# A change to a kernel

A Trainium2 kernel in raw Bass. Each change is traced through the code before it is run; then its result is given, and at the end why.

## The inputs

From the reference program:

~~~python
D_MODEL = 2048
BATCH = 1
SEQ = 256
DEPTH = 1
DEC_BATCH = 8
DEC_SEQ = 4
PAST_LEN = 256
PAGE_SIZE = 128
GDN_HEADS = 8
GDN_DK = 128
GDN_DV = 128
GDN_CONV = 4
GDN_CHUNK = 64
GDN_QK_W = GDN_HEADS * GDN_DK
GDN_V_W = GDN_HEADS * GDN_DV
DSA_HEADS = 8
DSA_KV_HEADS = 2
DSA_HEAD_DIM = 128
IDX_HEADS = 8
IDX_DIM = 64
IDX_SCALE = IDX_HEADS ** -0.5 * IDX_DIM ** -0.5
DSA_TOPK = 256
Q_BLOCK = 128
ROPE_THETA = 500000.0
ROPE_FRACTION = 4
D_FF = 5632
FFN_CONV = 3
NORM_EPS = 1e-6
kernel_name = "hybrid_gdn_dsa_convffn_decode_step"
~~~

The reference program's inputs, by name, type and shape:

~~~text
x_prompt: float32 [1, 256, 2048]
x_sample: float32 [8, 4, 2048]
c_prompt: float32 [1, 2048]
c_sample: float32 [8, 2048]
cache_k: float32 [1, 20, 128, 2, 128]
cache_v: float32 [1, 20, 128, 2, 128]
cache_idx_k: float32 [1, 20, 128, 64]
page_table: int32 [8, 2]
state_gdn: float32 [1, 8, 8, 128, 128]
state_gdn_conv: float32 [1, 8, 3, 3072]
state_ffn_conv: float32 [1, 8, 2, 11264]
w_ada: float32 [1, 2048, 12288]
b_ada: float32 [1, 12288]
g_norm1: float32 [1, 2048]
w_in: float32 [1, 2048, 10328]
w_gdn_conv: float32 [1, 4, 3072]
a_log: float32 [1, 8]
dt_bias: float32 [1, 8]
g_gdn_norm: float32 [1, 128]
w_gdn_out: float32 [1, 1024, 2048]
w_dsa_out: float32 [1, 1024, 2048]
w_o: float32 [1, 2048, 2048]
g_norm2: float32 [1, 2048]
w_up: float32 [1, 2048, 11264]
w_ffn_conv: float32 [1, 3, 11264]
b_ffn_conv: float32 [1, 11264]
w_down: float32 [1, 5632, 2048]
g_final: float32 [2048]
~~~

## The kernel

This version passes the check below. Parts that the changes do not touch are left out, as marked.

~~~python
from contextlib import ExitStack
import numpy as np
import concourse.bass as bass
from concourse import mybir
P = 128
D_MODEL, SEQ, DB, TS = 2048, 256, 8, 4
PAGE, PAST, NPOOL = 128, 256, 20
H, DK, CONV = 8, 128, 4
QH, KV, HD = 8, 2, 128
IH, ID = 8, 64
D_FF, FCONV = 5632, 3
ROPE_THETA, EPS = 500000.0, 1e-6
# ... lines 13 to 27 left out
LC, BL = 5, 32
# ... lines 29 to 166 left out
def constants():
# ... lines 168 to 175 left out
    c["lev"] = lev[:, LC:]
    c["levc"] = np.concatenate([lev[q:q + BL, :LC, q:q + BL] for q in range(0, P, BL)])
    c["idc"] = np.concatenate([np.eye(BL)] * (P // BL)).astype(f)
    c["own"] = np.repeat(np.eye(P // BL), BL, axis=0).astype(f)
# ... lines 180 to 225 left out
CONST_SIZE = {"ident": P, "ones": P, "folds": TB * NCP, "fold1": NCP, "eps": 1, "nhalf": 1, "one": 1, "neg": P, "lev": (LV - LC) * P, "levc": LC * BL, "idc": BL, "own": P // BL, "neg_s": P, "lev_s": 2 * P, "pnm": NS,
# ... lines 227 to 230 left out
def decoder_step(nc, A, O):
# ... lines 232 to 235 left out
    with ctx:
# ... lines 237 to 248 left out
        cv, off = {}, 0
        for name, size in CONST_SIZE.items():
# ... lines 251 to 253 left out
            cv[name] = consts[:, off:off + size]
            off += size
        ident, ones = cv["ident"], cv["ones"]
        lev = cv["lev"].rearrange("p (l i) -> p l i", l=LV - LC)
        levc = cv["levc"].rearrange("p (l i) -> p l i", l=LC)
        back = cv["back"].rearrange("p (r m n) -> p r m n", r=2, m=2)
        lev_s = cv["lev_s"].rearrange("p (l i) -> p l i", l=2)
        rope = cv["rope"].rearrange("p (m n) -> p m n", m=4)
        causal = cv["causal"].rearrange("p (c k) -> p c k", c=2)
        causal_s, sel, eps_c, one_c = cv["causal_s"], cv["sel"], cv["eps"], cv["one"]
# ... lines 264 to 292 left out
        og = Place(qkv_at).take("og", [P, 2 * H, N], f32r)
# ... lines 294 to 359 left out
        sq = np_.take("sq", [P, 2, N])
# ... lines 361 to 367 left out
        bt = gp.take("bt", [P, 2, 4, P])
        btc = Place(gp.at).take("btc", [P, LC, 4, BL])
        tt = gp.take("tt", [P, 8, P])
        dec = Place(gp.at).take("dec", [P, 4, P])
        x_p = gp.take("x_p", [P, 4, P])
        x_c = x_p[:, 0, :].rearrange("p (c n) -> p c n", c=4)
        kend = gp.take("kend", [P, 4, P])
# ... lines 375 to 386 left out
        u_t = gq.take("u_t", [P, 2, P])
# ... lines 388 to 391 left out
        st_p = gq.take("st_p", [P, 2, P])
        st_fin = gq.take("st_fin", [P, 2, P])
        r_1 = gq.take("r_1", [P, 2, P])
        ttc = gq.take("ttc", [P, 8, BL])
        b_c = r_1[:, 0, :].rearrange("p (c n) -> p c n", c=4)
# ... lines 397 to 416 left out
        nv = [nv_0[:, 0, :], nv_0[:, 1, :], nv_1[:, 0, :], nv_1[:, 1, :]]
# ... lines 418 to 425 left out
        ssq = sm.take("ssq", [P, 4])
# ... lines 427 to 440 left out
        fa = Place(qkv_at)
        act_hi = fa.take("act_hi", [P, 4 * FC, N], f32r)
        act_lo = fa.take("act_lo", [P, 4 * FC, N], f32r)
        assert fa.at <= dsa_at
        fp = Place(dsa_at)
        y_g = fp.take("y_g", [P, CT, N])
        y_v = fp.take("y_v", [P, CT, N])
        ftl = fp.take("ftl", [P, 2 * FT, HI_F])
        fpt = fp.take("fpt", [P, 2 * FT, FCONV - 1])
        assert fp.at <= rows_at
        fh = Place(np_.at)
        hcx = fh.take("hcx", [P, 2 * FT, NS])
        htmp = Place(ht_at).take("htmp", [P, 2 * FT, DB])
        for q_ in (pl, gq, tp, fh):
            assert q_.at <= nc.sbuf_usable_end, (q_.at, nc.sbuf_usable_end)
        bank = [ctx.enter_context(nc.psum_tensor(f"bank{i}", [P, 512], f32)) for i in range(8)]
        hs_p = bank[2][:, :].rearrange("p (k n) -> p k n", k=KT)
        def sem(name):
            return ctx.enter_context(nc.semaphore(name))
        raw_in = [sem(f"raw_in{i}") for i in range(RAW)]
        raw_free = [sem(f"raw_free{i}") for i in range(RAW)]
        hi_ready = sem("hi_ready")
        lo_ready = sem("lo_ready")
        ring_free = sem("ring_free")
        cond_cp = sem("cond_cp")
        cond_done = sem("cond_done")
        grp_free = [sem(f"grp_free{i}") for i in range(4)]
        act_in = sem("act_in")
        const_in, out_done = sem("const_in"), sem("out_done")
        x_back = [sem("x_back0"), sem("x_back1")]
        c_ready = sem("c_ready")
        sq_ready, sq_used, ssq_ready, rs_ready = sem("sq_ready"), sem("sq_used"), sem("ssq_ready"), sem("rs_ready")
        xr_ready, sq_sum = sem("xr_ready"), sem("sq_sum")
        h_t, h_hi_ready, h_lo_ready = sem("h_t"), sem("h_hi_ready"), sem("h_lo_ready")
        hs_t, hs_hi, hs_lo = sem("hs_t"), sem("hs_hi"), sem("hs_lo")
        conv_w, conv_y, conv_used = sem("conv_w"), sem("conv_y"), sem("conv_used")
# ... lines 477 to 483 stand in the diff
        g_pe = lambda u, what: len(g_steps) * u + g_steps.index(what) + 1
        q_steps = ["kt", "vt", "x0", "dt0", "x1", "dt1", "kss", "", "", "", "kt2", "u", "oc", "ss"] + 7 * [""] + ["ot"]
        q_pe = lambda s, what, n=0: len(q_steps) * s + q_steps.index(what) + 1 + n
        ada_free, pd_done, mix_part, mix_cast = sem("ada_free"), sem("pd_done"), sem("mix_part"), sem("mix_cast")
        X = {n: sem("dsa_" + n) for n in (
            "load raw rot rotb rotd v l8 iwt iwd sw idx rel acc iqm sidx srel ssc newk ikl kvl vt vtd clr qm "
            "s m p pn pt ptm pts o on ot end").split()}
        g_sig, mix_done = sem("g_sig"), sem("mix_done")
        x_done = sem("x_done")
        tap_done, y_done, sil_done = sem("tap_done"), sem("y_done"), sem("sil_done")
        act_done, act_hi_done, act_ready, down_done = sem("act_done"), sem("act_hi_done"), sem("act_ready"), sem("down_done")
        hist_z = sem("hist_z")
        y_ready, parked, bias_done = sem("y_ready"), sem("parked"), sem("bias_done")
        early_done, early_in = sem("early_done"), [sem(f"early_in{i}") for i in range(RAW_E)]
        E_BANK = (0, 2, 6)
        used = [0] * 4
        gbase = {}
        for name, groups, sets in (("in", N_IN, 2), ("go", KT // CT, 4), ("wo", KT // CT, 3),
                                   ("up0", 16, 2), ("dn0", 8, 2), ("up1", 16, 2), ("dn1", 8, 2), ("up2", 12, 2), ("dn2", 8, 2)):
            gbase[name] = list(used)
            for s_ in range(sets):
                used[(s_ + (name in ("go", "wo"))) % sets] += (groups - s_ + sets - 1) // sets
        def grp(name, sets, g, i=0, per=0):
            if name in ("go", "wo"):
                return (g + 1) % sets, gbase[name][(g + 1) % sets] + g // sets
            return g % sets, gbase[name][g % sets] + g // sets + i * (per // sets)
        stretches, uses = [], [0] * RAW
        for first, end, size in ((0, BASE["in"], RAW), (BASE["in"], BASE["in"] + 4 * N_IN, RAW_I), (BASE["mix"], BASE["mix"] + NFILL, RAW_M), (BASE["go"], NSLOTS, RAW)):
            stretches.append((first, end, size, list(uses)))
            for s_ in range(end - first):
                uses[s_ % size] += 1
        def raw_at(name, j, i=0, per=0):
            if name == "early":
                return j % RAW_E, j // RAW_E
            s_ = BASE[name] + j
            first, _, size, before = next(t for t in stretches if t[0] <= s_ < t[1])
# ... lines 520 to 555 left out
        def turned_tiles(m):
            n = TURNED[m]
            if n == 0:
                return ikk[0:ID, :].unsqueeze(1), 1
# ... lines 560 to 568 left out
        SMALL = slice(ID, ID + P)
# ... lines 570 to 573 left out
        def _(sp):
# ... lines 575 to 601 left out
            def gather_kv(k):
# ... lines 603 to 605 left out
                sp.dma_start(v_c[:, b, g, :],
                              A["cv"][ds(pid, 1), :, :].rearrange("s p n -> (s p) n")).then_inc(X["kvl"], 16)
# ... lines 608 to 618 left out
            for n, (first, end, size, before) in enumerate(stretches):
                if n == 0:
                    for what in FIRST:
# ... lines 622 to 626 left out
                        if what in (("ada1", 2), ("ada1", 4)):
                            k0, done = (0, x_back[0]) if what[1] == 2 else (KT // 2, x_back[1])
                            sp.dma_start(x[:, k0:k0 + KT // 2, :].rearrange("p k n -> p (k n)"),
                                         A["x"][:, k0 * N:(k0 + KT // 2) * N]).then_inc(done, 16)
# ... lines 631 to 693 left out
            sp.wait_ge(G["spout"], 16 * NPAIR)
# ... lines 695 to 697 left out
        def _(pool):
# ... lines 699 to 703 left out
            def lo(name, j, i=0, per=0):
# ... lines 705 to 707 left out
                cols = SMALL if small(name, j) else slice(0, CT * P)
# ... lines 709 to 717 left out
            def root_of_mean(out, sums, done):
# ... lines 719 to 721 left out
                nc.gpsimd.tensor_tensor(out, out, cv["nhalf"].to_broadcast(out.shape), ALU.pow).then_inc(done, 1)
            for p in range(NPOS):
                if pair_at(p) and pair_at(p)[0] and pair_at(p)[1] == 3:
                    pool.wait_ge(G["rs"], pair_at(p)[0])
                    root_of_mean(rsq[:, :], ssq[:, :], G["root"])
                if quad_at(p) and quad_at(p)[1] == 15:
                    pool.wait_ge(Q["rs"], quad_at(p)[0] + 1)
                    root_of_mean(rsq_s[:, :], ssq_s[:, :], Q["root"])
# ... lines 730 to 732 left out
                if p == NPOS - NTAIL + 1:
                    pool.wait_ge(G["rs"], NPAIR)
                    root_of_mean(rsq[:, :], ssq[:, :], G["root"])
# ... lines 736 to 740 left out
        def _(act):
# ... lines 742 to 766 left out
            def squares_of(n, i, s_, tile_done=None, before=0):
# ... lines 768 to 770 left out
                A_(sq[:, s_, :], x[:, ds(i * 2 + s_, 1), :].rearrange("p k n -> p (k n)"),
# ... lines 772 to 791 left out
            def tiles_round():
                for k in range(KT):
                    if k in (0, 4):
                        act.wait_ge(hs_t, 5 + k // 4)
                        ks = slice(0, 4) if k == 0 else slice(4, KT)
# ... lines 797 to 859 left out
            def first_squares(m):
                for t in (0, 4):
                    A_(sqp_2[m][:, t:t + 4, :], qkv[:, 8 * m + t:8 * m + t + 4, 0:SEQ], ACT.Square)
                A_(sqs[:, 8 * m:8 * m + 8, :], qkv[:, 8 * m:8 * m + 8, SEQ:], ACT.Square).then_inc(G["sq"], 1)
            def first_norms():
                act.wait_ge(G["ssq"], 4)
# ... lines 866 to 869 left out
                A_(tb[:, T_C, :], ln_t[:, 1, :], ACT.Exp, scale=-0.5).then_inc(G["ln"], 1)
# ... lines 871 to 957 left out
            for n in range(1, N_IN + 1):
# ... lines 959 to 997 left out
                if n in (4, 5):
                    for s_ in range(4):
                        m = 8 * (n - 4) + 2 * s_
                        relu_unit(m)
                        relu_unit(m + 1)
                        if s_ < 3:
                            hi_in(j + 1 + s_)
                        if s_ == 0 and n - 1 in TURNED:
                            turn_copy(n - 1)
                    continue
                if 0 <= u < UNITS:
                    probs(u)
                hi_in(j + 1)
                if n - 1 in TURNED:
                    turn_copy(n - 1)
                if KV <= u < UNITS:
                    probs_t(u)
                hi_in(j + 2)
                if n == 7:
                    for s_ in range(2):
                        act.wait_ge(X["sidx"], s_ + 1)
                        A_(rel_s[:, s_, :], bank[6 + s_][:, 0:L_S], ACT.Relu).then_inc(X["srel"], 1)
                if n == U_0:
                    act.wait_ge(X["clr"], 1)
                    act.dma_start(ccx[:, :, 0:HI_S], A["gdn_hist"].rearrange("p (t n) -> p t n", t=QKV_T)).then_inc(const_in, 16)
                if N_QKV <= n - 1 < N_IN - 1:
                    silu_tiles(n - 1)
                hi_in(j + 3)
                if n == N_IN - 4:
                    act.wait_ge(G["rq"], 1)
                    state_load(0, 0)
                    state_load(0, 1)
                if n == N_IN - 4:
                    early_gates()
                if n in (N_IN - 4, N_IN - 3):
                    first_squares(n - N_IN + 4)
                if n == N_IN - 1:
                    first_norms()
            def pair_norm(u):
                act.wait_ge(G["o"], u + 1)
                unused = [r_1[:, 0, :], r_1[:, 1, :], st_p[:, 0, :], st_p[:, 1, :]]
                for ch in range(4):
                    A_(unused[ch], o_t[:, ch, :], ACT.Square, scale=t_p(T_C, u, ch), accum_out=ssq[:, ch:ch + 1])
                act.drain()
                act.sem_inc(G["rs"], 1)
            def pair_store(u):
                act.dma_start(O["state_p"][2 * u:2 * u + 2, :, :].rearrange("h p n -> p h n"), st_fin[:, :, :]).then_inc(G["spout"], 16)
            def pair_round(u):
                act.wait_ge(G["og"], u + 1)
                A_(og[:, 2 * u:2 * u + 2, 0:SEQ], z[:, 2 * u:2 * u + 2, 0:SEQ], ACT.Copy).then_inc(G["oh"], 1)
            def pair_act(u, k):
# ... lines 1049 to 1054 stand in the diff
                    if l == 0:
                        act.wait_ge(G["bt"], 3 * u + 2)
                    if l < LC:
                        A_(x_p[:, 0, :], bank[3][:, 0:4 * BL], ACT.Copy).then_inc(G["xs"], 1)
                    elif l == LC:
                        for q in HALVES:
                            qs = slice(q, q + P // 2)
                            last = A_(x_p[qs, :, qs], bank[3][qs, :].rearrange("p (c n) -> p c n", c=4)[:, :, qs], ACT.Copy)
                        last.then_inc(G["xs"], 1)
                    else:
                        A_(x_p[:, :, :].rearrange("p c n -> p (c n)"), bank[3][:, :], ACT.Copy).then_inc(G["xs"], 1)
                if k in (16, 19):
# ... lines 1067 to 1074 stand in the diff
                    pair_round(u - 1)
            def quad_act(s, k):
                if k == 0:
                    act.wait_ge(Q["e"], s + 1)
                    A_(e_s[:, :], e_s[:, :], ACT.Exp).then_inc(Q["dec"], 1)
                if k == 1 and s:
                    act.wait_ge(sout[1], 32)
                    state_load(s, 1)
                if k in (2, 4):
                    act.wait_ge(Q["pe"], q_pe(s, f"x{k // 2 - 1}"))
                    A_(x_s[:, :], bank[7][:, 2 * P:3 * P], ACT.Copy).then_inc(Q["xs"], 1)
                if k == 11:
                    act.wait_ge(Q["pe"], q_pe(s, "u"))
                    A_(u_s[:, :], bank[7][:, 0:P], ACT.Copy).then_inc(Q["us"], 1)
                if k == 13:
                    act.wait_ge(Q["o"], s + 1)
                    A_(junk[:, :], o_s[:, :], ACT.Square, scale=t_q(T_C, s), accum_out=ssq_s[:, :])
                    act.drain()
                    act.sem_inc(Q["rs"], 1)
                if k == 14 and s == 0:
                    quad_tiles(1)
                if k in (15, 17, 19, 21):
                    state_store(s, (k - 15) // 2)
                if k in (16, 18):
                    act.wait_ge(sout[k // 2 - 8], 16 * (2 * s + 1))
                    state_load(s, 2 + k // 2 - 8)
                if k == 20 and s == 0:
                    act.wait_ge(sout[0], 32)
                    state_load(1, 0)
            def gate_tiles(j):
                what, m, _ = D_GROUPS[D_LAST[j]]
                if what == "ds":
                    return
                wait_fill(act, j)
                to = pd if what == "gd" else sg
                for c in range(CT):
                    last = A_(to[:, CT * m + c, :], bank[c][:, 0:N], ACT.Sigmoid)
                last.then_inc(g_sig, 1)
            quad_tiles(0)
            for p in range(NPOS):
# ... lines 1115 to 1118 left out
                if quad_at(p - 1) and quad_at(p - 1)[1] == QST - 1:
                    s = quad_at(p - 1)[0]
                    act.wait_ge(Q["og"], s + 1)
                    A_(og[:, 4 * s:4 * s + 4, SEQ:], z[:, 4 * s:4 * s + 4, SEQ:], ACT.Copy).then_inc(Q["oh"], 1)
                if p == NPOS - NTAIL:
                    pair_norm(NPAIR - 1)
# ... lines 1125 to 1226 left out
        def _(dve):
# ... lines 1228 to 1235 left out
            def cond_bias(n):
# ... lines 1237 to 1239 left out
                T_(ada[:, k:k + CT, :], bank[4 + q][:, CT * P:CT * P + CT * NCP].rearrange("p (c n) -> p c n", c=CT)[:, :, 0:NC],
                   vec[:, V_BADA + k:V_BADA + k + CT].unsqueeze(2).to_broadcast([P, CT, NC]), ALU.add).then_inc(bias_done, 1)
                if q:
                    dve.drain()
                    STT(amul[:, k - KT:k - KT + CT, :], ada[:, k:k + CT, :], 1.0,
                        vec[:, V_G1 + k - KT:V_G1 + k - KT + CT].unsqueeze(2).to_broadcast([P, CT, NC]), ALU.add, ALU.mult).then_inc(h_t, 1)
# ... lines 1246 to 1251 left out
            def scale_x(q):
                xq = x[:, 4 * q:4 * q + 4, :]
                T_(xq, xq, bank[7][:, 0:N].unsqueeze(1).to_broadcast([P, 4, N]), ALU.mult).then_inc(xr_ready, 1)
# ... lines 1255 to 1260 left out
            of_b = lambda a: a.unsqueeze(2).to_broadcast([P, 4, TS, DB])
            def samples(b):
                k = slice(4 * b, 4 * b + 4)
# ... lines 1264 to 1267 left out
            def lo_samples(b):
                k = slice(4 * b, 4 * b + 4)
# ... lines 1270 to 1308 left out
            of_b16 = lambda a: a.unsqueeze(2).to_broadcast([P, KT, TS, DB])
            def second_scale():
                STT(amul[:, :, :], ada[:, 4 * KT:5 * KT, :], 1.0, vec[:, V_G2:V_G2 + KT].unsqueeze(2).to_broadcast([P, KT, NC]), ALU.add, ALU.mult)
                dve.drain()
            def second_samples(ks, count):
                T_(hs_p[:, ks, :], hs[:, ks, :], bank[7][:, SEQ:N].unsqueeze(1).to_broadcast([P, count, NS]), ALU.mult)
                dve.drain()
                sh = ada[:, 3 * KT + ks.start:3 * KT + ks.stop, 1:NC].unsqueeze(2).to_broadcast([P, count, TS, DB])
# ... lines 1317 to 1324 left out
            def second_norm():
                ka, kb = slice(0, 4), slice(4, KT)
# ... lines 1327 to 1347 left out
            bc4 = lambda a, s: a.to_broadcast(s)
            def cos_part(n):
# ... lines 1350 to 1353 left out
                pr = slice(0, tiles.shape[0])
# ... lines 1355 to 1362 left out
            def sin_part(n):
# ... lines 1364 to 1366 left out
                pr = slice(0, turn_end(m))
# ... lines 1368 to 1374 left out
            def rows_part():
# ... lines 1376 to 1394 left out
                T_(rows[:, 3, SEQ:].rearrange("p (t b) -> p t b", b=DB), rows[:, 0, SEQ:].rearrange("p (t b) -> p t b", b=DB),
                   rows[:, 0, N - DB:N].unsqueeze(1).to_broadcast([H, TS, DB]), ALU.subtract).then_inc(row_dve, 1)
# ... lines 1397 to 1407 left out
            def iqm_half(u):
                pr = slice(ID * u, ID * (u + 1))
# ... lines 1410 to 1424 left out
            def prompt_rounds(r0, r1):
                for r in range(r0, r1):
                    take_eight(r, sets[0:2])
            def sample_rounds(r0, r1):
                for r in range(r0, r1):
# ... lines 1430 to 1463 left out
            def scores_part(u):
                dve.wait_ge(X["s"], u + 1)
                if u < KV:
# ... lines 1467 to 1474 left out
                    T_(pn[:, :].rearrange("p (t b) -> p t b", b=DB), s_s[:, PAST:].unsqueeze(2).to_broadcast([P, TS, DB]),
                       cv["pnm"].rearrange("p (t b) -> p t b", b=DB), ALU.mult)
# ... lines 1477 to 1495 left out
            def out_part(u):
# ... lines 1497 to 1507 left out
                dve.sem_inc(X["on"], 1)
            def keep_part(u):
                dve.wait_ge(X["ot"], u + 1)
# ... lines 1511 to 1524 left out
            def history():
                dve.wait_ge(const_in, 80)
                h0, h1, h2 = (ccx[:, :, m * DB:(m + 1) * DB] for m in range(CONV - 1))
                wq = lambda w_: vec[:, V_WC + w_ * QKV_T:V_WC + (w_ + 1) * QKV_T].unsqueeze(2).to_broadcast([P, QKV_T, DB])
# ... lines 1529 to 1562 left out
            def sample_rows():
                dve.wait_ge(row_act, 2)
                for m in range(4):
                    T_(rows_q[:, m, :, :], rows[:, m, SEQ:].unsqueeze(1).to_broadcast([H, H, NS]),
                       sel[0:H, :].unsqueeze(2).to_broadcast([H, H, NS]), ALU.mult)
# ... lines 1568 to 1570 left out
                dve.sem_inc(G["rq"], 1)
            def head_rows(u):
                for hh in range(2):
                    last = S_(rows_m[:, hh, :], rows[:, 0, 0:SEQ], sel[0:H, 2 * u + hh:2 * u + hh + 1], None, ALU.mult)
                last.then_inc(G["rowm"], 1)
            def first_tables():
                dve.wait_ge(G["tr"], 1)
# ... lines 1578 to 1583 left out
                for s in range(2):
                    S_(fb[:, s, :], cv["bcol"], t_q(T_F, s), None, ALU.mult)
                dve.drain()
            def last_tables():
                dve.wait_ge(G["ln"], 1)
# ... lines 1589 to 1596 left out
            for g in range(2):
                for c in range(DB // 2):
                    T_(lhs8[:, g, :].rearrange("p (c h t b) -> p c h t b", c=DB // 2, h=hg_, b=2)[:, c, :, :, :],
                       sm_iw[:, SEQ:].rearrange("p (t c b) -> p c t b", c=DB // 2, b=2)[:, c, :, :].unsqueeze(1).to_broadcast([H + IH, hg_, TS, 2]),
                       ident[0:H + IH, H + 4 * g:H + 4 * g + 4].unsqueeze(2).unsqueeze(3).to_broadcast([H + IH, hg_, TS, 2]), ALU.mult)
# ... lines 1602 to 1617 left out
            for hg in range(2):
                S_(wsel[:, hg, :].rearrange("p (c h n) -> p c h n", h=hg_, n=DB),
                   cv["tsel"].rearrange("p (c n) -> p c n", n=DB).unsqueeze(2).to_broadcast([P, P // NS, hg_, DB]),
# ... lines 1621 to 1635 left out
            for u in range(2):
                pr = slice(ID * u, ID * (u + 1))
# ... lines 1638 to 1699 left out
            def mix_bias(g):
                t = 2 * KT + CT * TB * g
                qc = lambda a: a.rearrange("p (q c) n -> p q c n", c=CT)
                dve.wait_ge(cond_done, 2 * KT // CT + g + 1)
                T_(qc(ada[:, t:t + CT * TB, :]),
                   bank[7][:, TURN_COL:TURN_COL + CT * TB * NCP].rearrange("p (c q n) -> p q c n", c=CT, q=TB)[:, :, :, 0:NC],
                   qc(vec[:, V_BADA + t:V_BADA + t + CT * TB].unsqueeze(2).to_broadcast([P, CT * TB, NC])), ALU.add).then_inc(ada_free, 1)
            def gated_sparse(j):
                what, m, _ = D_GROUPS[D_LAST[j]]
                if what != "ds":
                    return
                wait_fill(dve, j)
                dve.wait_ge(g_sig, m + 1)
                for c in range(CT):
                    last = T_(pd[:, CT * m + c, :], bank[c][:, 0:N], pd[:, CT * m + c, :], ALU.mult)
                last.then_inc(pd_done, 1)
            def pair_scale(u):
                dve.wait_ge(G["root"], u + 1)
                for ch in range(4):
                    S_(o_t[:, ch, :], o_t[:, ch, :], rsq[:, ch:ch + 1], t_p(T_C, u, ch), ALU.mult, ALU.mult)
                dve.drain()
                dve.sem_inc(G["on"], 1)
            def pair_gate(u):
                dve.wait_ge(G["ot"], u + 1)
                for hh in range(2):
                    h = 2 * u + hh
                    last = STT(z[:, h, 0:SEQ], bank[5][:, hh * SEQ:(hh + 1) * SEQ], vec[:, V_GN:V_GN + 1], z[:, h, 0:SEQ], ALU.mult, ALU.mult)
                last.then_inc(G["og"], 1)
            def pair_lo(u):
                dve.wait_ge(G["oh"], u + 1)
                T_(og[:, H + 2 * u:H + 2 * u + 2, 0:SEQ], z[:, 2 * u:2 * u + 2, 0:SEQ],
                   og[:, 2 * u:2 * u + 2, 0:SEQ].bitcast(f32), ALU.subtract).then_inc(G["ol"], 1)
            ch4 = lambda a: a.rearrange("p (c n) -> p c n", c=4)
            def level_mask(l):
                T_(bt[:, l % 2, :, :], ch4(bank[6][:, :]), lev[:, l - LC, :].unsqueeze(1).to_broadcast([P, 4, P]), ALU.mult).then_inc(G["bt"], 1)
            def small_masks():
                for q in range(0, P, BL):
                    CP(b_c[q:q + BL, :, :], ch4(bank[6][q:q + BL, :])[:, :, q:q + BL])
                dve.drain()
# ... lines 1739 to 1746 stand in the diff
                    for ch in range(4):
                        last = STT(dec[:, ch, :], bank[3][:, ch * P:(ch + 1) * P], t_p(T_GC, u, ch), cv["neg"], ALU.subtract, ALU.min)
                    last.then_inc(G["e"], 1)
                    dve.wait_ge(G["pe"], g_pe(u, "kt"))
                    for ch in range(4):
                        last = S_(kend[:, ch, :], bank[4][:, ch * P:(ch + 1) * P], t_p(T_F, u, ch), None, ALU.mult)
                    last.then_inc(G["kend"], 1)
                    d0 = tb[:, T_D, 0:2 * H].rearrange("p (c h) -> p h c", c=2)[:, 2 * u:2 * u + 2, :]
                    for m in range(2):
                        last = T_(ttc[:, 4 * m:4 * m + 4, :].rearrange("p (h c) n -> p h c n", h=2),
                                  cv["idc"].unsqueeze(1).unsqueeze(1).to_broadcast([P, 2, 2, BL]),
                                  d0.unsqueeze(3).to_broadcast([P, 2, 2, BL]), ALU.mult)
                    last.then_inc(G["t"], 1)
                    dve.wait_ge(G["dec"], u + 1)
                    T_(bank[6][:, :], bank[6][:, :], dec[:, :, :].rearrange("p c n -> p (c n)"), ALU.mult)
                    dve.drain()
                    small_masks()
                if k == 1:
                    dve.wait_ge(G["pe"], g_pe(u, "vt"))
                    for ch in range(4):
                        last = S_(nv[ch], bank[4][:, ch * P:(ch + 1) * P], t_p(T_N, u, ch), None, ALU.mult)
                    last.then_inc(G["nv"], 1)
                    T_(qkd[:, :, :].rearrange("p c n -> p (c n)"), bank[5][:, :], dec[:, :, :].rearrange("p c n -> p (c n)"), ALU.mult)
                    level_mask(LC)
                if k == 4:
                    level_mask(LC + 1)
                if k in range(3, 3 + 2 * LV, 2):
                    l = (k - 3) // 2
                    dve.wait_ge(G["pe"], g_pe(u, f"dt{l}"))
                    for q in HALVES if l == LC else ():
                        qs = slice(q, q + P // 2)
                        for m in range(2):
                            tv = tt[qs, 4 * m:4 * m + 4, qs]
                            last = T_(tv, tv, ch4(bank[4 + m][qs, :])[:, :, qs], ALU.subtract)
                    for m in range(0 if l == LC else 2 if l < LC else 1):
                        t_m, w_ = (ttc, 4 * BL) if l < LC else (tt, 4 * P)
                        tv = t_m[:, 4 * m:4 * m + 4, :].rearrange("p c n -> p (c n)")
                        last = T_(tv, tv, bank[4 + m][:, 0:w_], ALU.subtract)
                    if l == LC - 1:
# ... lines 1786 to 1791 left out
                if k == 17:
                    dve.wait_ge(G["pe"], g_pe(u, "s1"))
                    CP(st_p[:, :, :].rearrange("p h n -> p (h n)"), bank[3][:, 0:2 * P]).then_inc(G["s1c"], 1)
                    for hh in range(2):
                        CP(o_t[:, 2 * hh, :], bank[4][:, 2 * hh * P:(2 * hh + 1) * P])
                if k == 18:
                    dve.wait_ge(G["pe"], g_pe(u, "ks"))
                    for hh in range(2):
                        last = STT(r_1[:, hh, :], bank[5][:, hh * P:(hh + 1) * P], t_p(T_NE, u, 2 * hh + 1), nv[2 * hh + 1],
                                   ALU.mult, ALU.add)
                    last.then_inc(G["r1"], 1)
                    for hh in range(2):
                        S_(o_t[:, 2 * hh + 1, :], bank[5][:, (2 + hh) * P:(3 + hh) * P], t_p(T_E, u, 2 * hh + 1), None, ALU.mult)
                if k == 20:
                    dve.wait_ge(G["pe"], g_pe(u, "s2"))
                    dve.drain()
                    if u:
                        dve.wait_ge(G["spout"], 16 * u)
                    for hh in range(2):
                        h = 2 * u + hh
                        STT(st_fin[:, hh, :], st_p[:, hh, :], eend[:, H * DB + H + h:H * DB + H + h + 1],
# ... lines 1813 to 1821 left out
            def quad_dve(s, k):
                col = lambda m: bank[7][:, m * P:(m + 1) * P]
                if k == 0:
                    dve.wait_ge(Q["pe"], q_pe(s, "kt"))
                    STT(e_s[:, :], col(0), t_q(T_GC, s), cv["neg_s"], ALU.subtract, ALU.min).then_inc(Q["e"], 1)
# ... lines 1827 to 1829 left out
                    T_(kmask[:, :, :], col(3).unsqueeze(1).to_broadcast([P, DB, P]), fb[:, s, :].unsqueeze(2).to_broadcast([P, DB, P]), ALU.mult)
                    dve.wait_ge(Q["dec"], s + 1)
# ... lines 1832 to 1834 left out
                    T_(bt_s[:, :, :], col(1).unsqueeze(1).to_broadcast([P, 2, P]), lev_s, ALU.mult).then_inc(Q["bt"], 1)
                if k == 1:
                    dve.wait_ge(Q["pe"], q_pe(s, "vt"))
                    S_(nv_s[:, :], col(0), t_q(T_N, s), None, ALU.mult).then_inc(Q["nv"], 1)
# ... lines 1839 to 1855 left out
                if k == 17:
                    dve.wait_ge(Q["root"], s + 1)
                    S_(o_s[:, :], o_s[:, :], rsq_s[:, :], t_q(T_C, s), ALU.mult, ALU.mult).then_inc(Q["on"], 1)
# ... lines 1859 to 1868 left out
                if k == 21:
                    dve.wait_ge(Q["pe"], q_pe(s, "ot"))
                    zs = z[:, 4 * s:4 * s + 4, SEQ:]
                    STT(zs, col(0).rearrange("p (h n) -> p h n", h=4), vec[:, V_GN:V_GN + 1], zs, ALU.mult, ALU.mult).then_inc(Q["og"], 1)
            dve.wait_ge(out_done, 16 * 5)
            for p in range(NPOS):
# ... lines 1875 to 1878 left out
                if quad_at(p - 1) and quad_at(p - 1)[1] == QST - 1:
                    s = quad_at(p - 1)[0]
                    dve.wait_ge(Q["oh"], s + 1)
                    T_(og[:, H + 4 * s:H + 4 * s + 4, SEQ:], z[:, 4 * s:4 * s + 4, SEQ:],
                       og[:, 4 * s:4 * s + 4, SEQ:].bitcast(f32), ALU.subtract).then_inc(Q["ol"], 1)
# ... lines 1884 to 1895 left out
            dve.wait_ge(G["spout"], 16 * NPAIR)
# ... lines 1897 to 1916 left out
            def residual(bs, t, gate_tile):
# ... lines 1918 to 1921 left out
                for c in range(CT):
                    gt, ps = row(ada[:, ds(gate_tile + (t + c), 1), :]), bank[2 * bs + c][:, SEQ:N]
                    T_(tb(ps), tb(ps), gt[:, 1:NC].unsqueeze(1).to_broadcast([P, TS, DB]), ALU.mult)
# ... lines 1925 to 1929 left out
            def gather_squares(n, g):
                dve.wait_ge(sq_ready, 4 + (n - 1) * KT + 2 * g + 2)
                if g == 0:
                    CP(sq_acc[:, :, :], sq[:, :, :]).then_inc(sq_sum, 1)
                else:
                    dve.wait_ge(sq_sum, 4 + (n - 1) * (KT // CT - 1) + g)
                    T_(sq_acc[:, :, :], sq_acc[:, :, :], sq[:, :, :], ALU.add).then_inc(sq_sum, 1)
# ... lines 1937 to 1940 left out
            wf = lambda w_: vec[:, V_WF + w_ * 2 * FT:V_WF + (w_ + 1) * 2 * FT].unsqueeze(2).to_broadcast([P, 2 * FT, DB])
# ... lines 1942 to 2019 left out
        def _(pe):
            MM = nc.tensor.matmul
            row = lambda a: a.rearrange("p k n -> p (k n)")
            def tr(out, in_, n):
# ... lines 2024 to 2055 left out
            def late_turn():
                pe.wait_ge(cond_cp, 2 * KT // CT + NA // AS + 5)
                for c in range(CT):
                    last = MM(bank[7][:, TURN_COL + c * TB * NCP:TURN_COL + (c + 1) * TB * NCP], cond_t[:, c * P:(c + 1) * P],
                              cv["folds"], start=True, stop=True)
                last.then_inc(cond_done, 1)
            def turn(n):
                pe.wait_ge(cond_cp, n + 3)
                for c in range(CT):
                    last = MM(bank[4 + n % 2][:, CT * P + c * NCP:CT * P + (c + 1) * NCP], cond_2[n % 2][:, c * P:(c + 1) * P],
                              cv["fold1"], start=True, stop=True)
# ... lines 2067 to 2115 left out
            def norm_part(n, s_):
                pe.wait_ge(sq_ready, 4 + (n - 1) * KT + s_ + 1)
                MM(bank[7][:, 0:N], ones, sq[:, s_ % 2, :], start=False, stop=(s_ == KT - 1)).then_inc(sq_used, 1)
# ... lines 2119 to 2155 left out
            def weights_t():
                pe.wait_ge(parked, N_EARLY)
                pe.wait_ge(X["l8"], 1)
                for c in range(2):
                    tr(bank[6][:, c * (H + IH):(c + 1) * (H + IH)], sm_iw[:, c * P:(c + 1) * P], H + IH)
# ... lines 2161 to 2164 left out
            def values_t():
                pe.wait_ge(X["v"], 1)
                pe.wait_ge(X["rotd"], 4)
                for c in range(2):
                    for m in range(KV):
                        tr(bank[4][:, (c * KV + m) * P:(c * KV + m + 1) * P], dsa[:, QH + KV + m, c * P:(c + 1) * P], P)
                for m in range(KV):
                    ins = tr(bank[5][0:NS, m * P:(m + 1) * P], dsa[:, QH + KV + m, SEQ:], P)
                ins.then_inc(X["vt"], 1)
            def index_unit(m):
# ... lines 2175 to 2180 left out
                pr = slice(ID * (h_ % 2), ID * (h_ % 2) + ID)
# ... lines 2182 to 2213 left out
            def unit_turn(u):
                pe.wait_ge(X["p"], u + 1)
                if u < KV:
                    pe.wait_ge(X["pn"], u + 1)
                    for g in range(2):
                        tr(bank[5][:, g * P:(g + 1) * P], s_s[:, g * P:(g + 1) * P], P)
                    ins = tr(bank[5][0:NS, 2 * P:3 * P], pn[:, :], P)
                else:
                    for c in range(3):
                        ins = tr(bank[5][:, c * P:(c + 1) * P], s_p[:, c * P:(c + 1) * P], P)
                ins.then_inc(X["pt"], 1)
            def unit_values(u):
                if u < KV:
                    pe.wait_ge(X["ptm"], u + 1)
                    pe.wait_ge(X["vtd"], 1)
                    rows_c = lambda c: slice(NS * c, NS * (c + 1))
# ... lines 2230 to 2245 left out
            def unit_back(u):
                pe.wait_ge(X["on"], u + 1)
# ... lines 2248 to 2253 left out
                else:
                    for c in range(2):
                        ins = tr(bank[7][:, c * P:(c + 1) * P], o_n[:, c, :], P)
                ins.then_inc(X["ot"], 1)
            def token_rows():
                pe.wait_ge(row_act, 2)
                pe.wait_ge(G["rq"], 1)
                pe.wait_ge(X["end"], UNITS)
                for m in range(4):
                    for c in range(2):
                        tr(bank[6][:, m * NT + c * H:m * NT + (c + 1) * H], rows[:, m, c * P:(c + 1) * P], H)
# ... lines 2265 to 2268 left out
                MM(bank[6][:, P + H * DB:P + H * DB + 2 * H], ones[0:H, :], em[:, :, :].rearrange("p c h -> p (c h)"),
                   start=True, stop=True).then_inc(G["tr"], 1)
            def token_sums(part):
                m, t = 1 - part // 2, H * (part // 2)
                pe.wait_ge(G["sq"], part // 2 + 1)
# ... lines 2274 to 2281 left out
                ins.then_inc(G["ssq"], 1)
# ... lines 2283 to 2325 left out
            def quad_read(s, k):
                return {0: (Q["bt"], s + 1), 1: (Q["nv"], s + 1), 2: (Q["xs"], 2 * s + 1), 3: (Q["t"], 3 * s + 2), 4: (Q["xs"], 2 * s + 2),
                        5: (Q["t"], 3 * s + 3), **{6 + q: (Q["ksc"], 4 * s + q + 1) for q in range(4)}, 10: (Q["r"], s + 1), 11: (Q["us"], s + 1), 12: (Q["o"], s + 1),
                        21: (Q["og"], s + 1)}.get(k, (Q["up"], 8 * s + k - 12) if k > 12 else (Q["t"], 3 * s + 3))
            def fill_turn(g, done):
                pe.wait_ge(cond_cp, 2 * KT // CT + g + 4)
                pe.wait_ge(*(quad_read(*done) if done else (G["ln"], 1)))
                if g:
                    pe.wait_ge(ada_free, g)
                for c in range(CT):
                    last = MM(bank[7][:, TURN_COL + c * TB * NCP:TURN_COL + (c + 1) * TB * NCP], cond_t[:, c * P:(c + 1) * P],
                              cv["folds"], start=True, stop=True)
                last.then_inc(cond_done, 1)
            dh, dl = (lambda k: do_r[:, k, :]), (lambda k: do_r[:, LO_TILE[k], :])
            def fill(j, done):
# ... lines 2341 to 2357 left out
                if j in TURN_AT:
                    fill_turn(TURN_AT[j], done)
            blk = lambda n, ch: bank[n][:, ch * P:(ch + 1) * P]
            sub = lambda n, q, ch: bank[n][q:q + BL, ch * BL:(ch + 1) * BL]
            def pair_back(u):
                pe.wait_ge(G["on"], u + 1)
                for ch in range(4):
                    ins = tr(blk(5, ch), o_t[:, ch, :], P)
                ins.then_inc(G["ot"], 1)
            def pair_pe(u, k):
                part = lambda t, ch: qkv[:, t + 2 * u + ch // 2, (ch % 2) * P:(ch % 2 + 1) * P]
                if k == 0:
                    pe.wait_ge(G["rowm"], u + 1)
                    if u:
                        pe.wait_ge(G["o"], u)
                    else:
                        bs, cnt = grp("in", 2, N_IN - 2)
                        pe.wait_ge(grp_free[bs], cnt + 2)
                    for h_ in range(2):
                        ins = MM(bank[3][:, h_ * SEQ:(h_ + 1) * SEQ], ones[0:H, :], rows_m[:, h_, :], start=True, stop=True)
                    ins.then_inc(G["pe"], 1)
                    for ch in range(4):
                        MM(blk(6, ch), part(H, ch), part(H, ch), start=True, stop=True)
                        MM(blk(5, ch), part(H, ch), part(0, ch), start=True, stop=True)
                    for ch in range(4):
                        ins = tr(blk(4, ch), part(H, ch), P)
                    ins.then_inc(G["pe"], 1)
                if k == 1:
                    pe.wait_ge(G["kend"], u + 1)
                    for ch in range(4):
                        ins = tr(blk(4, ch), part(2 * H, ch), P)
                    ins.then_inc(G["pe"], 1)
                if k in range(2, 2 + 2 * LV, 2):
                    l = (k - 2) // 2
                    pe.wait_ge(G["t"], (LV + 1) * u + l + 1)
                    pe.wait_ge(G["bt"], 3 * u + max(1, l - LC + 2))
                    for ch in range(4):
                        if l < LC:
                            for q in range(0, P, BL):
                                ins = MM(sub(3, q, ch), btc[q:q + BL, l, ch, :], ttc[q:q + BL, 4 + ch, :], start=True, stop=True)
                        elif l == LC:
                            for q in HALVES:
                                qs = slice(q, q + P // 2)
                                ins = MM(blk(3, ch)[qs, qs], bt[qs, l % 2, ch, qs], tt[qs, 4 + ch, qs], start=True, stop=True)
                        else:
                            ins = MM(blk(3, ch), bt[:, l % 2, ch, :], tt[:, 4 + ch, :], start=True, stop=True)
                    ins.then_inc(G["pe"], 1)
                if k in range(3, 3 + 2 * LV, 2):
                    l = (k - 3) // 2
# ... lines 2407 to 2412 stand in the diff
                                MM(sub(4, q, ch), x_c[q:q + BL, ch, :], ttc[q:q + BL, ch, :], start=True, stop=True)
                        for ch in range(4):
                            for q in range(0, P, BL):
                                ins = MM(sub(5, q, ch), ttc[q:q + BL, ch, :], x_c[q:q + BL, ch, :], start=True, stop=True)
                    elif l == LC:
                        for ch in range(4):
                            for q in HALVES:
                                qs = slice(q, q + P // 2)
                                MM(blk(4, ch)[qs, qs], x_p[qs, ch, qs], tt[qs, ch, qs], start=True, stop=True)
                        for ch in range(4):
                            for q in HALVES:
                                qs = slice(q, q + P // 2)
                                ins = MM(blk(5, ch)[qs, qs], tt[qs, ch, qs], x_p[qs, ch, qs], start=True, stop=True)
                    else:
                        for ch in range(4):
                            ins = MM(blk(4, ch), x_p[:, ch, :], tt[:, ch, :], start=True, stop=True)
                    ins.then_inc(G["pe"], 1)
                if u and k == 15:
                    pair_back(u - 1)
                if k == 16:
                    pe.wait_ge(G["t"], (LV + 1) * (u + 1))
                    pe.wait_ge(G["nv"], u + 1)
                    for h_ in range(2):
                        ins = MM(blk(6, h_), tt[:, 2 * h_, :], nv[2 * h_], start=True, stop=True)
                    ins.then_inc(G["pe"], 1)
                if k == 17:
                    pe.wait_ge(G["us"], 2 * u + 1)
                    for h_ in range(2):
                        MM(blk(3, h_), kend[:, 2 * h_, :], u_t[:, h_, :], start=True, stop=True)
                    for h_ in range(2):
                        ins = MM(blk(4, 2 * h_), qkd[:, 2 * h_, :], u_t[:, h_, :], start=True, stop=True)
                    ins.then_inc(G["pe"], 1)
                if k == 18:
                    pe.wait_ge(G["s1c"], u + 1)
                    if u:
                        pe.wait_ge(G["og"], u)
                    for h_ in range(2):
                        MM(blk(5, h_), part(H, 2 * h_ + 1), st_p[:, h_, :], start=True, stop=True)
                    for h_ in range(2):
                        ins = MM(blk(5, 2 + h_), part(0, 2 * h_ + 1), st_p[:, h_, :], start=True, stop=True)
                    ins.then_inc(G["pe"], 1)
                if k == 19:
                    pe.wait_ge(G["r1"], u + 1)
                    for h_ in range(2):
                        ins = MM(blk(6, 2 + h_), tt[:, 2 * h_ + 1, :], r_1[:, h_, :], start=True, stop=True)
                    ins.then_inc(G["pe"], 1)
                if k == 20:
                    pe.wait_ge(G["us"], 2 * u + 2)
                    for h_ in range(2):
                        MM(blk(3, 2 + h_), kend[:, 2 * h_ + 1, :], u_t[:, h_, :], start=True, stop=True)
                        ins = MM(blk(4, 2 * h_ + 1), qkd[:, 2 * h_ + 1, :], u_t[:, h_, :], start=True, stop=True)
                    ins.then_inc(G["pe"], 1)
            def quad_pe(s, k):
                if k == 0:
                    pe.wait_ge(Q["kqv"], s + 1)
                    pe.wait_ge(G["rowm"], 1)
                    if s:
                        pe.wait_ge(Q["og"], s)
                    else:
                        pe.wait_ge(G["ln"], 1)
# ... lines 2473 to 2476 left out
                    tr(blk(7, 3), kv_s[:, 0, :], P).then_inc(Q["pe"], 1)
                if k == 1:
                    pe.wait_ge(Q["bt"], s + 1)
                    tr(blk(7, 0), kv_s[:, 1, :], P).then_inc(Q["pe"], 1)
                if k in (2, 4):
                    l = k // 2 - 1
                    pe.wait_ge(Q["t"], 3 * s + l + 1)
                    pe.wait_ge(Q["nv"], s + 1)
                    MM(blk(7, 2), bt_s[:, l, :], tt_s[:, 1, :], start=True, stop=True).then_inc(Q["pe"], 1)
                if k == 3:
                    pe.wait_ge(Q["xs"], 2 * s + 1)
                    MM(blk(7, 0), x_s[:, :], tt_s[:, 0, :], start=True, stop=True)
                    MM(blk(7, 1), tt_s[:, 0, :], x_s[:, :], start=True, stop=True).then_inc(Q["pe"], 1)
                if k == 5:
                    pe.wait_ge(Q["xs"], 2 * s + 2)
# ... lines 2492 to 2514 left out
                if k == 12:
                    pe.wait_ge(Q["us"], s + 1)
                    MM(blk(7, 1), qkd_s[:, :], u_s[:, :], start=True, stop=True).then_inc(Q["pe"], 1)
                if 13 <= k < 21:
# ... lines 2519 to 2523 left out
                    pr = slice(NS * (m // 2), NS * (m // 2 + 1))
# ... lines 2525 to 2527 left out
                if k == 21:
                    pe.wait_ge(Q["up"], 8 * s + 8)
                    pe.wait_ge(Q["on"], s + 1)
                    tr(blk(7, 0), o_s[:, :], P).then_inc(Q["pe"], 1)
            done, turned = None, 0
            for p in range(NPOS):
                if pair_at(p):
                    pair_pe(*pair_at(p))
                if quad_at(p):
                    if turned:
                        pe.wait_ge(ada_free, turned)
                    done = quad_at(p)
                    quad_pe(*done)
                if p == NPOS - NTAIL + 3:
                    pair_back(NPAIR - 1)
                for j in GAPS[p]:
                    fill(j, done)
                    turned += j in TURN_AT
            pe.wait_ge(G["ol"], NPAIR)
            pe.wait_ge(Q["ol"], 2)
            oh, ol = (lambda k: og[:, k, :]), (lambda k: og[:, H + k, :])
            for m in range(KT // CT):
# ... lines 2550 to 2553 left out
                group("go", 4, m, 2 * m, 2, oh, ol)
# ... lines 2555 to 2609 left out
def kernel(**inputs):
    import concourse.bacc as bacc
    from concourse.bass_utils import run_bass_kernel_spmd
    I = {k: np.asarray(v) for k, v in inputs.items()}
    w_in = I["w_in"][0]
    cuts = np.cumsum([QKV_T * P, Z_T * P, H, H, QH * HD, KV * HD, KV * HD, IH * ID, ID, IH, D_MODEL, D_MODEL])
    qkv_w, z_w, a_w, b_w, dq_w, dk_w, dv_w, iq_w, ik_w, iw_w, gg_w, gd_w = np.split(w_in, cuts[:-1], axis=1)
# ... lines 2617 to 2640 left out
    A = {
# ... lines 2642 to 2654 left out
        "cv": I["cache_v"][0].reshape(NPOOL, PAGE, KV * HD),
# ... lines 2656 to 2673 left out
    def split(a):
        return a[:SEQ], a[SEQ:].reshape(TS, DB, -1).transpose(1, 0, 2)
# ... lines 2676 to 2678 left out
    yp, ys = split(tokens(o["y"], KT))
    kp, ks = split(tokens(o["k"], KV))
    vp, vs = split(tokens(o["v"], KV))
    ip, isa = split(tokens(o["ik"], 1))
# ... lines 2683 to 2692 left out
~~~

## The check

Each version is built for the chip and then run in the instruction-level simulator with its race detector on. The run must end, and the outputs must be finite and agree with the reference within bounds. A version can fail by a data race, a semaphore race, a deadlock, NaN or inf, wrong values, a read of memory that it has not written, or a refusal by the build. The simulator fills memory that was never written with NaN and refuses most reads of bytes that still belong to an earlier tile. The race detector takes semaphore waits and drains, with what follows from them, as order. Queue order serves between TensorE's matmuls and transposes, except in the row-tile case below; on another engine it does not order a compute instruction's write after an earlier compute instruction's read, whatever the distance. It also counts as data races, when nothing orders them, two engines on one PSUM bank and 32-partition quadrant, reads included; two matmuls from different row tiles of one tiling mode into one bank and quadrant; and two Pool instructions in which different Q7 cores both read or both write the same 16 partitions, the cores being counted from each operand's start partition. A wait on an engine's compute instruction covers its earlier compute instructions. Most reads of SBUF or PSUM bytes last written under another tensor's name are refused, padding included.

## Change 1, to the kernel above

~~~diff
--- before.py
+++ after.py
@@ -477,7 +477,7 @@
         small_done = sem("small_done")
         row_dve, row_act = sem("row_dve"), sem("row_act")
         G = {n: sem("gdn_" + n) for n in (
-            "pe rq tr sq ssq ln rowm e dec kend nv t bt xs us s1c r1 o rs root on ot og oh ol spout").split()}
+            "pe rq tr sq ssq ln rowm e dec kend nv t bt xs us s1c r1 o rs root on ot og oh ol spout w").split()}
         Q = {n: sem("quad_" + n) for n in "pe kqv e dec nv t bt xs ksc r us o rs root on up og oh ol".split()}
         sin, sout = [sem("quad_sin0"), sem("quad_sin1")], [sem("quad_sout0"), sem("quad_sout1")]
         g_steps = ["bc", "kt", "vt"] + [f"{n}{l}" for l in range(LV) for n in ("x", "dt")] + ["u0", "s1", "ks", "u1", "s2"]
@@ -1049,6 +1049,8 @@
                 if k == 0:
                     act.wait_ge(G["e"], u + 1)
                     A_(dec[:, :, :], dec[:, :, :], ACT.Exp).then_inc(G["dec"], 1)
+                if u and k == 2:
+                    pair_norm(u - 1)
                 if k in range(2, 2 + 2 * LV, 2):
                     l = (k - 2) // 2
                     act.wait_ge(G["pe"], g_pe(u, f"x{l}"))
@@ -1067,8 +1069,6 @@
                     m = (k - 16) // 3
                     act.wait_ge(G["pe"], g_pe(u, f"u{m}"))
                     A_(u_t[:, :, :].rearrange("p h n -> p (h n)"), bank[6][:, 2 * m * P:2 * (m + 1) * P], ACT.Copy).then_inc(G["us"], 1)
-                if u and k == 2:
-                    pair_norm(u - 1)
                 if u and k == 3:
                     pair_store(u - 1)
                 if u and k == 17:
@@ -1739,8 +1739,10 @@
                 T_(btc[:, :, :, :], b_c[:, :, :].unsqueeze(1).to_broadcast([P, LC, 4, BL]),
                    levc.unsqueeze(2).to_broadcast([P, LC, 4, BL]), ALU.mult).then_inc(G["bt"], 1)
             def widen():
-                T_(tt[:, :, :].rearrange("p m (q n) -> p m q n", q=P // BL), ttc[:, :, :].unsqueeze(2).to_broadcast([P, 8, P // BL, BL]),
-                   cv["own"].unsqueeze(1).unsqueeze(3).to_broadcast([P, 8, P // BL, BL]), ALU.mult).then_inc(G["t"], 1)
+                for m, done in ((1, G["t"]), (0, G["w"])):
+                    ms = slice(4 * m, 4 * m + 4)
+                    T_(tt[:, ms, :].rearrange("p m (q n) -> p m q n", q=P // BL), ttc[:, ms, :].unsqueeze(2).to_broadcast([P, 4, P // BL, BL]),
+                       cv["own"].unsqueeze(1).unsqueeze(3).to_broadcast([P, 4, P // BL, BL]), ALU.mult).then_inc(done, 1)
             def pair_dve(u, k):
                 if k == 0:
                     dve.wait_ge(G["pe"], g_pe(u, "bc"))
@@ -2407,6 +2409,8 @@
                     pe.wait_ge(G["xs"], LV * u + l + 1)
                     if l == 0:
                         pe.wait_ge(G["bt"], 3 * u + 2)
+                    if l == LC:
+                        pe.wait_ge(G["w"], u + 1)
                     if l < LC:
                         for ch in range(4):
                             for q in range(0, P, BL):
~~~

### Trace

1. The hunks in order.
 - The `G` name list gains "w", so there is one new semaphore.
 - In `pair_act`, `pair_norm(u - 1)` at `k == 2` moves ahead of the `k in range(2, 2 + 2 * LV, 2)` block. It touches `r_1`, `st_p`, `o_t`, `ssq`, and `G["o"]`, `G["rs"]`.
 - The old call after the `k in (16, 19)` block is removed.
 - `widen` becomes two half writes of `tt`: slots 4:8 increment `G["t"]`, then slots 0:4 increment `G["w"]`.
 - `pair_pe` at odd `k` waits `G["w"] >= u + 1` when `l == LC`.

2. New semaphore. `G["w"]` is incremented once per `widen`. `LV` is 7: `lev` is indexed `l - LC` by `level_mask(LC)` and `level_mask(LC + 1)`, and LC is 5. `widen` belongs to `l == LC - 1`, although its call site is among left-out lines. For u = 0, 1, 3 the waits are 1, 2, 4, one per pair. Only DVE increments it, so no other increment can meet the wait.

3. Count of `G["t"]`. The old `widen` gave one increment and the new one gives one, on the first half. The waits `(LV + 1) * u + l + 1` and `(LV + 1) * (u + 1)` keep their values.

4. Does PE read a half of `tt` too early? At k = 12 (l = 5) the x step reads `tt[qs, 4 + ch, qs]`, the half done before `G["t"]`. At k = 13 the dt step reads `tt[qs, ch, qs]`, slots 0:4, after `G["w"] >= u + 1`. The later l = 6 and u0 reads come after DVE increments that follow dt5. Both halves are covered.

5. Does the second half write meet another access? `btc` starts where `tt` starts, and takes 5*4*32 = 640 of 1024 floats. PE reads `btc` up to x4, and DVE has waited for `dt4` before `widen`, which covers x4. DVE's later in-place subtract at l = 5 waits for dt5, issued after PE's waits on t and w. The operand shapes are [P, 4, 4, 32] throughout, so the form stays legal.

6. Moved call. What did the removed position wait for? At k = 2, l = 0, ACT formerly ran `act.wait_ge(G["pe"], g_pe(u, "x0"))` and then `act.wait_ge(G["bt"], 3 * u + 2)` before reaching `pair_norm(u - 1)`. Now `pair_norm` comes first, with only `act.wait_ge(G["o"], u)` of its own, a signal of the previous pair.

7. Which bytes does it write? `unused = [r_1[:, 0, :], r_1[:, 1, :], st_p[:, 0, :], st_p[:, 1, :]]`. And `b_c = r_1[:, 0, :].rearrange("p (c n) -> p c n", c=4)`, so the first square overwrites all of `b_c`.

8. Who uses `b_c` at that time? DVE in `pair_dve(u, 0)` runs `dve.wait_ge(G["dec"], u + 1)`, multiplies bank 6, drains, then in `small_masks` copies four 32-partition blocks into `b_c`, drains, and reads `b_c` into `btc` with `.then_inc(G["bt"], 1)`, bringing it to 3u + 1.

9. Run for u = 1. ACT at k = 0 waits `G["e"] >= 2`, performs Exp on `dec` and increments `G["dec"]` to 2. At k = 1 `pair_act` prints nothing. At k = 2 it waits `G["o"] >= 1`, true since pair 0, and writes 128 columns into `r_1[:, 0, :]`. DVE, released by the same `G["dec"]` = 2, writes and reads `b_c` in that interval. The order formerly came from `G["bt"] >= 5` (btc is the fourth increment, `level_mask(LC)` the fifth). Engines run independently and synchronize only through semaphores, as the Trainium skill's Architecture page states.

10. Could other ACT work between k = 0 and k = 2 supply the order? A quad step might: `quad_act` at its own k = 0 waits `Q["e"]`, a DVE increment that could come after `small_masks`. Most quad steps have no such wait, and the two quads cannot be assumed to supply one at each of u = 1, 2, 3. The schedule of `quad_at` and lines 1115 to 1118 are left out, so full closure is not printed. No pair-side wait closes it: PE's k = 1 wait is on `kend`, which precedes `small_masks`.

11. Other regions of the moved call. `st_p` for pair u is written by DVE at k = 17, far later. The `ssq` consumer uses `G["rs"]`, whose count is unchanged. No cycle appears: `pair_norm` needs only pair u - 1's `G["o"]`, so nothing new hangs.

12. Weighing. The `widen` split is ordered by `G["t"]` and `G["w"]`. The moved squares lose the `G["bt"]` wait that kept them behind the `b_c` accesses, leaving ACT writes unordered with DVE writes and reads of the same bytes. Wrong values could follow on some timings, but the race detector would meet the unordered pair first. The forecast is a data race on `r_1[:, 0, :]`.

Verdict before the run: it fails with a data race (chance of passing: 6 in 100).

### Result

The version failed with a data race.

~~~text
RaceCondition: Single-core race (core 0)
WRITE(r_1_147) without proper synchronization with prior op WRITE(r_1_147) which is DVE instruction #632, but this WRITE is only synchronized with DVE instructions through #624.
Prior Instruction I-6721 : DVE TensorCopy out=[dt.float32@r_1_147_set:[[256, 32], [1, 128]]] in=[dt.float32@bank6_set:[[512, 32], [128, 4], [1, 32]]] 
Current Instruction I-3477 : ACT Activation wait:S[gdn_o]>=1 out=[dt.float32@r_1_147_set:[[256, 128], [1, 128]], dt.float32@ssq_173_set:[[4, 128], [1, 1]]] in=[dt.float32@o_t_142_set:[[512, 128], [1, 128]], 0, dt.float32@tb_167_set+90:[[144, 128], [1, 1]], 0] func=ActivationFunctionType.Square 
~~~

## Trying a fix

Steps 6 to 9 found it: DVE #632 is a `small_masks` copy from bank6 into `b_c`, inside r_1_147. The ACT Square, waiting only gdn_o>=1, is ordered through DVE #624. It needs a `G["bt"]` wait for `3 * u + 1`, after the `btc` multiply reads `b_c`.

~~~diff
--- before.py
+++ after.py
@@ -1051,4 +1051,5 @@
                     A_(dec[:, :, :], dec[:, :, :], ACT.Exp).then_inc(G["dec"], 1)
                 if u and k == 2:
+                    act.wait_ge(G["bt"], 3 * u + 1)
                     pair_norm(u - 1)
                 if k in range(2, 2 + 2 * LV, 2):
~~~

The `btc` multiply's increment brings `G["bt"]` to 3u + 1, so the wait covers the copies into `b_c`, its read and all earlier DVE work on `st_p`. It needs only `G["dec"]`, which ACT gave at k = 0, and asks less than the kept wait for 3u + 2, so a deadlock is unlikely. The remaining risk is a hidden fault in the split `widen`, whose `G["t"]` and `G["w"]` counts agree with the PE waits, or at a left-out line. Chance of passing: 90 in 100.

The patched version passed the check.

The run confirms that the `G["bt"]` wait closes the race and that the split `widen` passes with it; the patched version was not run on a chip. It cures the fault, giving up the squares' overlap with `small_masks` and the `btc` multiply. `pair_norm` still precedes the `x0` wait. "It needs only `G["dec"]`" is false: DVE first also waits for `G["pe"]` at `bc` and `kt`. No other printed place needs mending.

## Why change 1 failed

Deciding rule, from the check and the Trainium skill's Architecture page: engines synchronize only through semaphores, so `G["dec"]`, which ACT raises and DVE waits for, leaves ACT's later writes unordered with what DVE does after that wait.

Before the change two waits protected `b_c`: `G["bt"]` at 3u + 2, and `x0`, which PE issues only after `G["bt"]` at 3u + 1.

Wrong values could follow on a chip: squares that land in `b_c` after its copies and before `btc` is built would corrupt the small levels (not run).

The trace in hindsight. The forecast was right. Steps 6 to 8 decided it and hold, as does step 9's interleaving for u = 1: the lost waits, the alias of `b_c` on `r_1`, and DVE's accesses to it after `G["dec"]`.

Steps 9 and 12 credit the old order to `G["bt"]` alone. ACT's wait for `x0`, also lost by the move, gave it too, since PE waits for `G["bt"]` >= 3u + 1 before `x0`.

Step 2's place for `widen` and step 10 rested on left-out lines. The failed run settles step 10 for u = 1: nothing else supplied the order. The split `widen` and `G["w"]`, cleared in steps 2 to 5, stand in the patched version, which passed. No second fault was named.

To carry over. When a call that scribbles on borrowed scratch is moved ahead of other waits on its engine, list the waits it formerly followed and check every alias of the scratch (here `b_c` on `r_1`) for another engine's accesses which those waits ordered.
